# A change to a kernel

A Trainium2 kernel in Tile for eight cores. Each change is traced through the code before it is run; then its result is given, and at the end why.

## The inputs

From the reference program:

~~~python
D_MODEL = 1024
BATCH = 1
SEQ = 512
DEPTH = 2
N_EVEN = (DEPTH + 1) // 2
N_ODD = DEPTH // 2
ROPE_THETA = 10000.0
BLOCK = 128
NORM_EPS = 1e-5
RET_HEADS = 8
RET_DK = D_MODEL // RET_HEADS
RET_DV = D_MODEL // RET_HEADS
RET_QK_WIDTH = RET_HEADS * RET_DK
RET_WIDTH = RET_HEADS * RET_DV
LRU_WIDTH = D_MODEL
LRU_BLOCKS = 8
LRU_BLOCK_DIM = LRU_WIDTH // LRU_BLOCKS
CONV_WIDTH = 4
LRU_C = 8.0
DIFF_HEADS = 8
DIFF_DH = D_MODEL // DIFF_HEADS
DIFF_DV = 2 * DIFF_DH
DIFF_QK_WIDTH = 2 * DIFF_HEADS * DIFF_DH
DIFF_WIDTH = DIFF_HEADS * DIFF_DV
EVEN_IN = 3 * RET_QK_WIDTH + RET_WIDTH + 2 * LRU_WIDTH
EVEN_MIX = RET_WIDTH + LRU_WIDTH
ODD_IN = 2 * DIFF_QK_WIDTH + 2 * DIFF_WIDTH
ODD_MIX = DIFF_WIDTH
DEEPNORM_ALPHA = (2.0 * DEPTH) ** 0.25
DEEPNORM_BETA = (8.0 * DEPTH) ** -0.25
kernel_name = "hybrid_retention_rglru_diffattn_deepnorm"
~~~

The reference program's inputs, by name, type and shape, before any split over the cores:

~~~text
x: bfloat16 [1, 512, 1024]
ev_w_in: bfloat16 [1, 1024, 6144]
ev_conv_w: bfloat16 [1, 4, 1024]
ev_conv_b: bfloat16 [1, 1024]
ev_gate_a_w: bfloat16 [1, 8, 128, 128]
ev_gate_a_b: bfloat16 [1, 1024]
ev_gate_x_w: bfloat16 [1, 8, 128, 128]
ev_gate_x_b: bfloat16 [1, 1024]
ev_lru_lambda: bfloat16 [1, 1024]
ev_ret_gn_g: bfloat16 [1, 1024]
ev_ret_gn_b: bfloat16 [1, 1024]
ev_w_out: bfloat16 [1, 2048, 1024]
ev_ln_g: bfloat16 [1, 1024]
ev_ln_b: bfloat16 [1, 1024]
od_w_in: bfloat16 [1, 1024, 8192]
od_lambda_q1: bfloat16 [1, 128]
od_lambda_k1: bfloat16 [1, 128]
od_lambda_q2: bfloat16 [1, 128]
od_lambda_k2: bfloat16 [1, 128]
od_subln_g: bfloat16 [1, 256]
od_w_out: bfloat16 [1, 2048, 1024]
od_ln_g: bfloat16 [1, 1024]
od_ln_b: bfloat16 [1, 1024]
~~~

## The kernel

This version passes the check below. Lines that stand in the diff are not repeated here, as marked.

~~~python
import math
import ml_dtypes
import numpy as np
import concourse.bass as bass
from concourse import mybir
BF = mybir.dt.bfloat16
F32 = mybir.dt.float32
F16 = mybir.dt.float16
FR = mybir.dt.float32r
I32 = mybir.dt.int32
ALU = mybir.AluOpType
ACT = mybir.ActivationFunctionType
AX = mybir.AxisListType
G8 = [list(range(8))]
ALPHA = 4.0 ** 0.25
LINIT = 0.8 - 0.6 * math.exp(-0.3)
EPS = 1e-5
TINY = 2.0 ** -64
SCALE = 128.0 ** -0.5
MAGIC = float(0x5F3759DF)
C8 = ("core_a", "core_b", "hbm")
def input_shard_spec():
    v = (None, C8)
    return {
        "ev_conv_w": (None, None, C8),
        "ev_conv_b": v,
        "ev_gate_a_w": (None, C8, None, None),
        "ev_gate_a_b": v,
        "ev_gate_x_w": (None, C8, None, None),
        "ev_gate_x_b": v,
        "ev_lru_lambda": v,
        "ev_ret_gn_g": v,
        "ev_ret_gn_b": v,
    }
def _tables():
    s = np.arange(512, dtype=np.float64)
    f = 10000.0 ** (-np.arange(64, dtype=np.float64) / 64)
# ... lines 38 to 44 stand in the diff
    mask = np.where(k <= q, 0.0, -1e30)
    ident = np.eye(128)
    pair = np.where(q % 32 == k % 32, 1.0 / 1024, 0.0)
    hi = np.float32(ml_dtypes.bfloat16(ALPHA))
    lo = np.float32(ml_dtypes.bfloat16(ALPHA - hi))
    asel = np.zeros((128, 2, 2, 32))
    for a in range(2):
        for t in range(32):
            asel[a * 32 + t, a, 0, t] = hi
            asel[a * 32 + t, a, 1, t] = lo
    pack = np.concatenate([ident, mask, perm, pair, asel.reshape(128, 128)], 1).astype(ml_dtypes.bfloat16)
    lg = np.log(1.0 - 2.0 ** (-5.0 - np.arange(8.0)))
    rel = np.arange(512)[None, :] - np.arange(128)[:, None]
    dec = np.where(rel[None] >= 0, np.exp(lg[:, None, None] * np.maximum(rel, 0)[None]), 0.0) * SCALE
    rows = np.zeros((4, 384))
    for j in range(4):
        rows[j, j * 32:(j + 1) * 32] = 1.0
    rows[0, 128:256] = -1.0
    rows[1, 128:256] = 1.0
    rows[0, 256:384] = 1.0
    return pack, trig, dec.astype(np.float16), rows.astype(ml_dtypes.bfloat16)
def kernel(tc, ins, outs):
    nc = tc.nc
    out = outs[0]
    pack_np, trig_np, dec_np, rows_np = _tables()
    pack_d = nc.inline_tensor(pack_np, name="packtab")
    trig_d = nc.inline_tensor(trig_np, name="trigtab")
    dec_d = nc.inline_tensor(dec_np, name="dectab")
    rows_d = nc.inline_tensor(rows_np, name="rowstab")
    pid = nc.sync.partition_id()
    V, S, T, P, SP = nc.vector, nc.scalar, nc.tensor, nc.gpsimd, nc.sync
    with (
        tc.sbuf_pool(name="sb", bufs=1) as sb,
        tc.sbuf_pool(name="wk", bufs=2) as wk,
        tc.psum_pool(name="ps", bufs=2) as ps,
    ):
        def mm(shape=(128, 512), dt=F32):
            return ps.tile(list(shape), dt, name="mm", tag="mm", bufs=2)
        def tp(shape=(128, 512), dt=F32):
            return ps.tile(list(shape), dt, name="tp", tag="tp", bufs=3)
        def sp_(shape=(128, 512), dt=F32):
            return ps.tile(list(shape), dt, name="s", tag="s", bufs=3)
# ... lines 87 to 95 stand in the diff
                         (P, 8, "ev_ret_gn_g"), (P, 9, "ev_ret_gn_b")):
# ... lines 97 to 118 stand in the diff
        for i, nm in enumerate(["ev_ln_g", "ev_ln_b", "od_ln_g", "od_ln_b"]):
            P.dma_start(out=lnr[:, i, :], in_=ins[nm][:, :].rearrange("o (h c) -> (o h) c", h=4))
        lqk = sb.tile([2, 2, 128], BF, name="lqk")
        for i, nm in enumerate(["od_lambda_q1", "od_lambda_q2"]):
            P.dma_start(out=lqk[i:i + 1, 0, :], in_=ins[nm][:, :])
        for i, nm in enumerate(["od_lambda_k1", "od_lambda_k2"]):
            P.dma_start(out=lqk[i:i + 1, 1, :], in_=ins[nm][:, :])
        slr = sb.tile([1, 256], BF, name="slr")
        P.dma_start(out=slr[:], in_=ins["od_subln_g"][:, :])
# ... lines 128 to 162 stand in the diff
        P.tensor_scalar(ah[:, 2, :], ident, ALPHA - hi, None, ALU.mult)
        identh = ah[:, 0, :]
        wz = sb.tile([128, 512], BF, name="wz")
        V.memset(wz[:], 0.0)
        for _ in range(2):
            wp = mm()
            for i in range(4):
                T.matmul(wp[:], lhsT=wz[:, 0:128], rhs=wz[:], start=i == 0, stop=i == 3)
        xT = sb.tile([128, 8, 512], BF, name="xT")
        pc = sb.tile([128, 10], F32, name="pc")
        diag = sb.tile([128, 4, 128], BF, name="diag")
        hp = sb.tile([128, 12], F32, name="hp")
        conv_b, lamc = pc[:, 4:5], pc[:, 7:8]
        def transpose_x(t2):
            for k2 in range(4):
                xp = tp((128, 2, 2, 128), BF)
                for k in range(2):
                    for t in range(2):
                        T.transpose(xp[:, k, t, :], x_sb[:, t2 * 2 + t, (k2 * 2 + k) * 128:(k2 * 2 + k + 1) * 128], ident)
                dst = xT[:, k2 * 2:k2 * 2 + 2, t2 * 256:(t2 + 1) * 256]
                src = xp[:].rearrange("p k t f -> p k (t f)")
                if k2 % 2:
# ... lines 185 to 220 stand in the diff
            S.activation(y, v, ACT.Ln, bias=bias)
            return S.activation(y, y, ACT.Exp, scale=-0.5)
# ... lines 223 to 243 stand in the diff
            T.matmul(gx_ps[:], lhsT=gw[:, 1, :], rhs=xc[:], start=True, stop=True)
            ta = sb.tile([128, 512], F32, name="ta")
# ... lines 246 to 261 stand in the diff
                for t_ in tanhs:
                    after(pre, t_)
# ... lines 264 to 274 stand in the diff
                    S.activation(tz[:, c], tz[:, c], ACT.Ln)
                    S.activation(tz[:, c], tz[:, c], ACT.Exp, scale=0.5)
                (V if a == 0 else P).tensor_tensor(u[:, c], u[:, c], tz[:, c], ALU.mult)
                V.tensor_tensor_scan(hl[:, c], av[:, c], u[:, c], 0.0 if a == 0 else hl[:, 255:256], ALU.mult, ALU.add)
                P.tensor_tensor(mix[a][:, :, 1, :], hl[:, c].rearrange("p (s t) -> p s t", t=32),
                                sgf[:, 1, c].rearrange("p (s t) -> p s t", t=32), ALU.mult)
# ... lines 281 to 294 stand in the diff
            if dve:
                V.tensor_tensor(dst, ra[:], r[:], ALU.add)
            else:
                S.activation(dst, r[:], ACT.Copy, scale=scale)
            yield
        def warm(n):
# ... lines 301 to 317 stand in the diff
            for t in range(2):
                for k in range(8):
                    last = T.matmul(p_[:, t, :], lhsT=xT[:, k, (2 * a + t) * 128:(2 * a + t + 1) * 128], rhs=ew[:, 2, k, :],
                             start=k == 0, stop=k == 7)
            S.copy(vce[:, 2 * a:2 * a + 2, :], p_[:])
            return last
        def retain(a):
            qT = kq[a][:, 1, :]
            st = wk.tile([128, 4, 256], FR, name="st")
            nj = 2 * a + 2
            for j in range(nj):
                n = 128 if j == nj - 1 else 256
                o = 256 - n
                s_ps = sp_()
                T.matmul(s_ps[:, 0:n], lhsT=kq[j // 2][:, 0, (j % 2) * 128:(j % 2 + 1) * 128], rhs=qT[:, o:256], start=True, stop=True)
                d0 = a * 256 + o - j * 128
                i_ = V.tensor_tensor(st[:, j, o:256], s_ps[:, 0:n], dec[:, d0:d0 + n], ALU.mult)
            sts.append(i_)
            yield
            ret = tp((128, 2, 128))
            st6 = wk.tile([128, 2, 6], F32, name="st6")
            mv = wk.tile([128, 2, 2], F32, name="mv")
            for i in range(2):
                for j in range(2 * a + i + 1):
                    T.matmul(ret[:, i, :], lhsT=st[:, j, i * 128:(i + 1) * 128], rhs=vce[:, j, :], start=j == 0, stop=j == 2 * a + i)
            for i in range(2):
                V.bn_stats(st6[:, i, :], ret[:, i, :])
                V.bn_aggr(mv[:, i, :], st6[:, i, :])
            rs = wk.tile([128, 2], F32, name="rs")
            act_rsqrt(rs[:], mv[:, :, 1], epst[:])
            rn = wk.tile([128, 2, 128], F16, name="rn")
            for i in range(2):
                i_ = V.tensor_scalar(rn[:, i, :], ret[:, i, :], mv[:, i, 0:1], rs[:, i:i + 1], ALU.subtract, ALU.mult)
            rns.append(i_)
            yield
            rt = tp((128, 256), F16)
            for i in range(2):
                T.transpose(rt[:, i * 128:(i + 1) * 128], rn[:, i, :], identh)
            rg = wk.tile([128, 256], F32, name="rg")
# ... lines 357 to 369 stand in the diff
            first = None
            for n, (b, r) in enumerate(order):
                if n == 8:
                    yield
                for q in range(4):
                    i_ = T.matmul(z[q * 32:(q + 1) * 32, :], lhsT=m[:, r, b, :], rhs=wo(b, r)[:, q * 256:(q + 1) * 256],
                                  start=False, stop=n == len(order) - 1, tile_position=(0, q * 32))
                    if n == 0 and q == 0:
                        res.append(i_)
        def act_rsqrt2(y, v, scale):
            l_ = S.activation(y, v, ACT.Ln, scale=scale, bias=epst[:])
            e_ = S.activation(y, y, ACT.Exp, scale=-0.5)
            return l_, e_
        def layer_norm(z, gi, dst, res):
            sq = wk.tile([128, 256], BF, name="sq")
            sv = wk.tile([128, 2], F32, name="sv")
            S.activation(sq[:], z[:], ACT.Square, accum_out=sv[:, 1:2])
            V.reduce_sum(sv[:, 0:1], z[:], axis=AX.X)
            yield
            pm = tp((128, 2))
            T.matmul(pm[:], lhsT=pairm[:], rhs=sv[:], start=True, stop=True)
            q4 = wk.tile([128, 4], F32, name="q4")
            V.tensor_copy(q4[:, 0:2], pm[:])
            V.scalar_tensor_tensor(q4[:, 2:3], q4[:, 0:1], q4[:, 0:1], q4[:, 1:2], ALU.mult, ALU.subtract)
            res.extend(act_rsqrt2(q4[:, 3:4], q4[:, 2:3], -1.0))
            zc = wk.tile([128, 256], F32, name="zc")
            V.scalar_tensor_tensor(zc[:], z[:], q4[:, 0:1], lng[:, gi, :], ALU.subtract, ALU.mult)
            V.scalar_tensor_tensor(dst, zc[:], q4[:, 3:4], lng[:, gi + 1, :], ALU.mult, ALU.add)
# ... lines 398 to 414 stand in the diff
            for j in range(2):
                T.transpose(htp[:, j * 4:(j + 1) * 4, :].rearrange("p q t -> p (q t)"), hown[a][:, j * 128:(j + 1) * 128], identh)
            hTo = wk.tile([128, 8, 32], F16, name="hTo")
            S.copy(hTo[:], htp[:])
            with tc.collective(replica_groups=G8, shared_outs=[hT[a][:]], sems=1, stream=a) as cc:
                inc = cc.remote_dma_broadcast_einops(hT[a][:], hTo[:], remote_sem=cc.sems[0], repeat="R p k t -> S p k R t")
                cc.wait_inc(cc.sems[0], inc, acquire=[hT[a][:]])
            yield
        sync = mybir.DependencyClass.Sync
        ln1, ln2 = [], []
        kt = lambda k: (k % 2) * 4 + k // 2
        kTo = sb.tile([128, 2, 512], FR, name="kTo")
        qTo = [sb.tile([128, 2, 256], FR, name=f"qTo{a}") for a in range(2)]
        v2 = sb.tile([128, 4, 256], BF, name="v2")
        gate = sb.tile([128, 4, 256], F32, name="gate")
        mx2 = [sb.tile([128, 8, 2, 32], BF, name=f"mx2{a}") for a in range(2)]
        rmx2 = [sb.tile([128, 8, 2, 32], BF, name=f"rmx2{a}") for a in range(2)]
        def odd_k(a, i, dst):
            p_ = mm((128, 2, 256))
            first = None
            for h in range(2):
                for k in range(8):
                    i_ = T.matmul(p_[:, h, :], lhsT=ow[:, k, i, h * 128:(h + 1) * 128], rhs=hT[a][:, kt(k)].rearrange("p r t -> p (r t)"),
# ... lines 438 to 446 stand in the diff
            for k in range(8):
                if k == 4:
                    yield
                T.matmul(p_[:].rearrange("p a b -> p (a b)"), lhsT=hT[a][:, kt(k), 4 * (t % 2):4 * (t % 2) + 4].rearrange("p r t -> p (r t)"),
                         rhs=ow[:, k, 2:4, :].rearrange("p a b -> p (a b)"), start=k == 0, stop=k == 7)
            th = wk.tile([128, 256], F32, name="th2")
            with tc.issue_after(tset.ins):
                i_ = S.activation(th[:], p_[:, 1, :], ACT.Tanh, scale=0.5)
            S.copy(v2[:, t, :], p_[:, 0, :])
            tanhs.append(i_)
            yield
            V.scalar_tensor_tensor(gate[:, t, :], th[:], 1.0, p_[:, 1, :], ALU.add, ALU.mult)
            P.tensor_tensor(gate[:, t, :], gate[:, t, :], sgr[:], ALU.mult)
            yield
        def soft(t, res):
            n = (t + 1) * 128
            both = []
            if t < 2:
                s_ps = sp_((128, 2, 256))
                sv = [s_ps[:, h, 0:n] for h in range(2)]
            else:
                sv = [sp_()[:, 0:n] for h in range(2)]
            m4 = wk.tile([128, 3, 2], F32, name="m4")
            for h in range(2):
                T.matmul(sv[h], lhsT=qTo[t // 2][:, h, (t % 2) * 128:(t % 2 + 1) * 128], rhs=kTo[:, h, 0:n], start=True, stop=False)
                T.matmul(sv[h][:, t * 128:n], lhsT=ident, rhs=mask, start=False, stop=True)
            if t < 2:
                V.reduce_max(m4[:, 0, :], s_ps[:, :, 0:n], axis=AX.X, negate=True)
            p_ = wk.tile([128, 2, 512], BF, name="p")
            for h in range(2):
                if t >= 2:
                    V.reduce_max(m4[:, 0, h:h + 1], sv[h], axis=AX.X, negate=True)
                S.activation(p_[:, h, 0:n], sv[h], ACT.Exp, bias=m4[:, 0, h:h + 1], accum_out=m4[:, 1, h:h + 1])
            dg = wk.tile([128, 2, 128], BF, name="dg")
            for h in range(2):
                V.reciprocal(m4[:, 2, h:h + 1], m4[:, 1, h:h + 1])
                V.tensor_scalar(dg[:, h, :], ident, m4[:, 2, h:h + 1], None if h == 0 else nlam[:], ALU.mult, *(() if h == 0 else (ALU.mult,)))
            yield
            w_ps = tp()
            for b in range(t + 1):
                for h in range(2):
                    T.matmul(w_ps[:, b * 128:(b + 1) * 128], lhsT=p_[:, h, b * 128:(b + 1) * 128], rhs=dg[:, h, :], start=h == 0, stop=h == 1)
            wT = wk.tile([128, 512], BF, name="wT")
            V.tensor_copy(wT[:, 0:n], w_ps[:, 0:n])
            res.append(wT)
            yield
        def attend(ts, wTs):
            a, m = ts[0] // 2, len(ts)
            o = tp((128, m, 256))
            sq = wk.tile([128, 256], BF, name="sq")
            o4 = wk.tile([128, 4, 2], F32, name="o4")
            for i, t in enumerate(ts):
                for b in range(t + 1):
                    T.matmul(o[:, i, :], lhsT=wTs[i][:, b * 128:(b + 1) * 128], rhs=v2[:, b, :], start=b == 0, stop=b == t)
            for i in range(m):
                S.activation(sq[:], o[:, i, :], ACT.Square, accum_out=o4[:, 0, i:i + 1])
            y = o4[:, 1, 0:m]
            if a == 0:
                vv, t_ = o4[:, 2, 0:m], o4[:, 3, 0:m]
                V.tensor_scalar(vv, o4[:, 0, 0:m], 1.0 / 256, EPS, ALU.mult, ALU.add)
                V.tensor_scalar(y.bitcast(I32), vv.bitcast(I32), -0.5, MAGIC, ALU.mult, ALU.add)
                for _ in range(2):
                    V.tensor_tensor(t_, y, y, ALU.mult)
                    V.scalar_tensor_tensor(t_, t_, -0.5, vv, ALU.mult, ALU.mult)
                    V.scalar_tensor_tensor(y, t_, 1.5, y, ALU.add, ALU.mult)
            else:
                with tc.issue_after(tset2.ins):
                    act_rsqrt2(y, o4[:, 0, 0:m], 1.0 / 256)
            on = wk.tile([128, m, 256], BF, name="on")
            for i, t in enumerate(ts):
                V.scalar_tensor_tensor(on[:, i, :], o[:, i, :], o4[:, 1, i:i + 1], gate[:, t, :], ALU.mult, ALU.mult)
            yield
            for i, t in enumerate(ts):
                ot = tp((128, 2, 4, 32), BF)
                for e in range(2):
                    T.transpose(ot[:, e].rearrange("p s t -> p (s t)"), on[:, i, e * 128:(e + 1) * 128], ident)
                S.copy(mx2[a][:, (t % 2) * 4:(t % 2) * 4 + 4].rearrange("p s e t -> p e s t"), ot[:])
            yield
        ov = out[0].rearrange("(a r t) (q c) -> a q t r c", a=2, t=32, q=4)
        def odd_out(a):
            z = zbank()
            for c in range(2):
                T.matmul(z[:], lhsT=ah[:, 1 + c, :], rhs=hown[a][:], start=c == 0, stop=False)
            yield from out_proj(z, rmx2[a], lambda b, r: wo2[r // 2][:, (r % 2) * 2 + b, :],
                                [(b, r) for r in range(8) for b in range(2)], [])
            oown = wk.tile([128, 256], BF, name="oown")
            with tc.issue_after(tset2.ins):
                yield from layer_norm(z, 2, oown[:], ln2)
            yield
            oall = oboth[:, a]
            with tc.collective(replica_groups=G8, shared_outs=[oall], sems=4, stream=a) as cc:
                inc = [cc.remote_dma_broadcast_einops(oall[h * 32:(h + 1) * 32], oown[h * 32:(h + 1) * 32, :],
                                                      remote_sem=cc.sems[h], repeat="R p f -> S p R f") for h in range(4)]
                for h in range(4):
                    cc.wait_inc(cc.sems[h], inc[h], acquire=[oall[h * 32:(h + 1) * 32]])
# ... lines 542 to 573 stand in the diff
                ls = sb.tile([2, 2], F32, name="ls")
                lsb = sb.tile([2, 128], F32, name="lsb")
                nlam = sb.tile([128, 1], F32, name="nlam")
                sgr = sb.tile([128, 256], F32, name="sgr")
# ... lines 578 to 609 stand in the diff
            next(q0)
            next(q0)
            next(k0)
            tset = S.preload_act_table_set("exp_and_others")
            for l_ in ln1:
                after(tset, l_)
            v = [odd_vg(t) for t in range(4)]
            ws = []
            f = [soft(t, ws) for t in range(4)]
            next(v[0])
            next(q0)
            next(v[0])
            next(v[0])
            next(f[0])
            next(v[1])
            next(v[1])
            next(v[1])
            next(f[1])
            next(k1)
            next(k1)
            next(f[0])
            next(f[1])
            next(q1)
            next(q1)
            next(k1)
            a0 = attend((0, 1), ws)
            next(a0)
            next(v[2])
            next(q1)
            next(v[2])
            next(f[2])
            next(v[3])
# ... lines 642 to 648 stand in the diff
            next(v[2])
            next(f[3])
            next(v[3])
            a1 = [attend((t,), [ws[t]]) for t in (2, 3)]
            next(a1[0])
            next(a1[1])
            g0, g1 = odd_out(0), odd_out(1)
# ... lines 656 to 662 stand in the diff
            warm(3)
            next(g1)
            next(g1)
            next(g1)
            next(g1)
~~~

## The check

Each version is built for the chip and then run in the instruction-level simulator with its race detector on. The run must end, and the outputs must be finite and agree with the reference within bounds. A version can fail by a data race, a semaphore race, a deadlock, NaN or inf, wrong values, a read of memory that it has not written, or a refusal by the build. The simulator fills memory that was never written with NaN and refuses most reads of bytes that still belong to an earlier tile. Tile gives a tile its slot at its first write; tiles of one tag take their slots in the order in which the code first writes them, while other ready work may be reordered; a deadlock over slots is found when the kernel is built.

## Change 1, to the kernel above

~~~diff
--- before.py
+++ after.py
@@ -38,7 +38,7 @@
     ang = f[:, None] * s[None, :]
     cos = np.concatenate([np.cos(ang), np.cos(ang)], 0)
     sin = np.concatenate([np.sin(ang), -np.sin(ang)], 0)
-    trig = np.concatenate([cos, sin], 1).astype(np.float16)
+    trig = np.concatenate([cos[:, :256], sin[:, :256], cos[:, 256:], sin[:, 256:]], 1).astype(np.float16)
     perm = np.zeros((128, 128))
     perm[np.arange(128), (np.arange(128) + 64) % 128] = 1.0
     q, k = np.arange(128)[:, None], np.arange(128)[None, :]
@@ -87,9 +87,7 @@
         x_sb = sb.tile([128, 4, 1024], BF, name="x_sb", tag="big")
         pack = sb.tile([128, 640], BF, name="pack")
         ident, mask = pack[:, 0:128], pack[:, 128:256]
-        S.dma_start(out=pack[:], in_=pack_d[:, :])
-        for t in range(4):
-            (S if t == 2 else SP).dma_start(out=x_sb[:, t, :], in_=ins["x"][0, t * 128:(t + 1) * 128, :])
+        S.dma_start(out=pack[:, 0:128], in_=pack_d[:, 0:128])
         S.preload_act_table_set("natural_log_exp_and_others")
         prow = sb.tile([10, 128], BF, name="prow")
         for e, r, nm in ((S, 7, "ev_lru_lambda"), (P, 4, "ev_conv_b"), (P, 5, "ev_gate_a_b"), (P, 6, "ev_gate_x_b"),
@@ -97,22 +95,32 @@
             e.dma_start(out=prow[r:r + 1, :], in_=ins[nm][:, :])
         S.dma_start(out=prow[0:4, :], in_=ins["ev_conv_w"][0])
         gw = sb.tile([128, 2, 128], BF, name="gw")
-        S.dma_start(out=gw[:, 0, :], in_=ins["ev_gate_a_w"][0, 0])
-        S.dma_start(out=gw[:, 1, :], in_=ins["ev_gate_x_w"][0, 0])
         ew = sb.tile([128, 6, 8, 128], BF, name="ew")
         ewin = ins["ev_w_in"][0].rearrange("(k p) e -> p k e", p=128)
         def load_ew(i):
             SP.dma_start(out=ew[:, i], in_=ewin[:, :, bass.ds(pid * 128 + i * 1024, 128)])
+        trig = sb.tile([128, 2, 2, 256], F16, name="trig")
+        def load_x(t):
+            SP.dma_start(out=x_sb[:, t, :], in_=ins["x"][0, t * 128:(t + 1) * 128, :])
+        def load_trig(a):
+            SP.dma_start(out=trig[:, a], in_=trig_d[:, a * 512:(a + 1) * 512].rearrange("p (c f) -> p c f", c=2))
+        load_x(0)
+        load_x(1)
         load_ew(4)
+        load_x(2)
+        load_x(3)
         load_ew(3)
+        SP.dma_start(out=gw[:, 0, :], in_=ins["ev_gate_a_w"][0, 0])
+        SP.dma_start(out=gw[:, 1, :], in_=ins["ev_gate_x_w"][0, 0])
         load_ew(5)
         load_ew(1)
-        trig = sb.tile([128, 1024], F16, name="trig")
-        SP.dma_start(out=trig[:], in_=trig_d[:, :])
+        load_trig(0)
         load_ew(0)
         load_ew(2)
         dec = sb.tile([128, 512], F16, name="dec")
         SP.dma_start(out=dec[:], in_=dec_d[bass.ds(pid, 1), :, :].rearrange("o p f -> (o p) f"))
+        SP.dma_start(out=pack[:, 128:640], in_=pack_d[:, 128:640])
+        load_trig(1)
         rows = sb.tile([4, 384], BF, name="rows")
         P.dma_start(out=rows[:], in_=rows_d[:, :])
         lnr = sb.tile([4, 4, 256], BF, name="lnr")
@@ -128,35 +136,23 @@
         xown = sb.tile([64, 1024], BF, name="xown")
         for a in range(2):
             SP.dma_start(out=xown[a * 32:(a + 1) * 32, :], in_=ins["x"][0, bass.ds(pid * 32 + a * 256, 32), :])
-        wo1 = [sb.tile([128, 4, 1024], BF, name=f"wo1{j}", tag=f"wo1{j}") for j in range(4)]
-        w1v = ins["ev_w_out"][0].rearrange("(k p) e -> p k e", p=128)
-        for j in (2, 3, 0, 1):
-            for i in range(4):
-                SP.dma_start(out=wo1[j][:, i, :], in_=w1v[:, j * 4 + i, :])
+        wo1 = sb.tile([128, 2, 1024], BF, name="wo1")
+        for b in (1, 0):
+            SP.dma_start(out=wo1[:, b, :], in_=ins["ev_w_out"][0, bass.ds(pid * 128 + b * 1024, 128), :])
         ow = sb.tile([128, 8, 4, 256], BF, name="ow")
-        pre_ow, pre_w2 = {}, {}
+        pre_ow = {}
         owin = ins["od_w_in"][0].rearrange("(k p) e -> p k e", p=128)
         for i in (1, 0, 2, 3):
             for k in (0, 4):
                 pre_ow.setdefault(i, []).append(SP.dma_start(out=ow[:, k:k + 4, i, :], in_=owin[:, k:k + 4, bass.ds(pid * 256 + i * 2048, 256)]))
-        wo2 = [sb.tile([128, 4, 1024], BF, name=f"wo2{j}", tag=f"wo1{j}" if j > 1 else f"wo2{j}") for j in range(4)]
-        w2v = ins["od_w_out"][0].rearrange("(k p) e -> p k e", p=128)
-        for j in range(4):
-            for i in range(4):
-                pre_w2[j, i] = SP.dma_start(out=wo2[j][:, i, :], in_=w2v[:, j * 4 + i, :])
         cr = sb.tile([128, 2, 128], FR, name="cr")
         P.tensor_copy(cr[:, 0, :], ident)
         P.tensor_copy(cr[:, 1, :], pack[:, 256:384])
         identr, permr = cr[:, 0, :], cr[:, 1, :]
         pairm = sb.tile([128, 128], F32, name="pairm")
-        npairm = sb.tile([128, 128], F32, name="npairm")
-        one1 = sb.tile([1, 129], F32, name="one1")
-        P.memset(one1[:, 0:128], 1.0)
-        P.memset(one1[:, 128:129], EPS)
         P.tensor_copy(pairm[:], pack[:, 384:512])
         asel = pack[0:64, 512:640].rearrange("p (a c t) -> p a c t", a=2, c=2)
         ah = sb.tile([128, 3, 128], F16, name="ah")
-        P.tensor_scalar(npairm[:], pack[:, 384:512], -1.0, None, ALU.mult)
         hi = float(np.float16(ALPHA))
         P.tensor_copy(ah[:, 0, :], ident)
         P.tensor_scalar(ah[:, 1, :], ident, hi, None, ALU.mult)
@@ -185,36 +181,24 @@
                     S.copy(dst, src)
                 else:
                     V.tensor_copy(dst, src)
-        transpose_x(0)
-        transpose_x(1)
-        pps = tp((128, 10), BF)
-        T.transpose(pps[:], prow[:], ident[0:10, 0:10])
-        V.tensor_copy(pc[:], pps[:])
-        for k in range(4):
-            V.tensor_scalar(diag[:, k, :], ident, pc[:, k:k + 1], None, ALU.mult)
-        V.scalar_tensor_tensor(hp[:, 0:1], lamc, -1.0, lamc, ALU.mult, ALU.min)
-        S.activation(hp[:, 1:2], hp[:, 0:1], ACT.Exp)
-        sp_ln = S.activation(hp[:, 2:3], hp[:, 1:2], ACT.Ln, bias=1.0)
-        with tc.issue_after(sp_ln.ins):
-            S.preload_act_table_set("exp_and_others")
-        V.tensor_scalar(hp[:, 3:4], lamc, -1.0, 0.0, ALU.mult, ALU.max)
-        V.tensor_tensor(hp[:, 2:3], hp[:, 2:3], hp[:, 3:4], ALU.add)
-        V.tensor_scalar(hp[:, 4:5], hp[:, 2:3], 4.0, None, ALU.mult)
-        V.tensor_scalar(hp[:, 5:6], hp[:, 2:3], -4.0, None, ALU.mult)
-        V.tensor_scalar(hp[:, 6:7], hp[:, 2:3], -8.0, None, ALU.mult)
-        V.tensor_scalar(hp[:, 7:9], pc[:, 5:7], 0.5, None, ALU.mult)
-        V.tensor_scalar(hp[:, 9:11], pc[:, 8:10], 0.5, None, ALU.mult)
-        def rsqrt(*cols):
-            w = [(wk.tile([128, 2], F32, name=f"nt{i}"), y, v) for i, (y, v) in enumerate(cols)]
-            for t, y, v in w:
-                V.tensor_scalar(y.bitcast(I32), v.bitcast(I32), -0.5, MAGIC, ALU.mult, ALU.add)
-            for t, y, v in w:
-                V.tensor_scalar(t[:, 1:2], v, -0.5, None, ALU.mult)
-            for _ in range(2):
-                for t, y, v in w:
-                    V.tensor_scalar(t[:, 0:1], y, y, t[:, 1:2], ALU.mult, ALU.mult)
-                for t, y, v in w:
-                    V.scalar_tensor_tensor(y, t[:, 0:1], 1.5, y, ALU.add, ALU.mult)
+        def small_params():
+          pps = tp((128, 10), BF)
+          T.transpose(pps[:], prow[:], ident[0:10, 0:10])
+          V.tensor_copy(pc[:], pps[:])
+          for k in range(4):
+              V.tensor_scalar(diag[:, k, :], ident, pc[:, k:k + 1], None, ALU.mult)
+          V.scalar_tensor_tensor(hp[:, 0:1], lamc, -1.0, lamc, ALU.mult, ALU.min)
+          S.activation(hp[:, 1:2], hp[:, 0:1], ACT.Exp)
+          sp_ln = S.activation(hp[:, 2:3], hp[:, 1:2], ACT.Ln, bias=1.0)
+          with tc.issue_after(sp_ln.ins):
+              S.preload_act_table_set("exp_and_others")
+          V.tensor_scalar(hp[:, 3:4], lamc, -1.0, 0.0, ALU.mult, ALU.max)
+          V.tensor_tensor(hp[:, 2:3], hp[:, 2:3], hp[:, 3:4], ALU.add)
+          V.tensor_scalar(hp[:, 4:5], hp[:, 2:3], 4.0, None, ALU.mult)
+          V.tensor_scalar(hp[:, 5:6], hp[:, 2:3], -4.0, None, ALU.mult)
+          V.tensor_scalar(hp[:, 6:7], hp[:, 2:3], -8.0, None, ALU.mult)
+          V.tensor_scalar(hp[:, 7:9], pc[:, 5:7], 0.5, None, ALU.mult)
+          V.tensor_scalar(hp[:, 9:11], pc[:, 8:10], 0.5, None, ALU.mult)
         epst = sb.tile([128, 1], F32, name="epst")
         V.memset(epst[:], EPS)
         def act_rsqrt(y, v, bias):
@@ -223,21 +207,32 @@
         def after(later, earlier, cls=mybir.DependencyClass.NoSync):
             tc.add_manual_dep(later.ins, earlier.ins.name, mybir.DependencyInfo(cls, mybir.DependencyReason.DATA), reason="order")
         mix = [sb.tile([128, 8, 2, 32], BF, name=f"mix{a}") for a in range(2)]
-        rmix = [sb.tile([128, 8, 2, 32], BF, name=f"rmix{a}") for a in range(2)]
+        part = [sb.tile([128, 8, 256], BF, name=f"part{a}") for a in range(2)]
+        rpart_ = sb.tile([128, 2, 8, 256], BF, name="rpart", tag="wo23")
+        rpart = [rpart_[:, a] for a in range(2)]
         tanhs, rns, sts = [], [], []
         sgf = sb.tile([128, 2, 512], F32, name="sgf")
-        def lru():
+        xb = sb.tile([128, 515], BF, name="xb")
+        V.memset(xb[:, 0:3], 0.0)
+        def proj_xb(a):
+            p_ = mm((128, 256))
+            for k in range(8):
+                T.matmul(p_[:], lhsT=ew[:, 4, k, :], rhs=xT[:, k, a * 256:a * 256 + 256], start=k == 0, stop=k == 7)
+            V.tensor_copy(xb[:, 3 + a * 256:259 + a * 256], p_[:])
+        def silu(i, w):
             p_ = mm()
             for k in range(8):
-                T.matmul(p_[:], lhsT=ew[:, 4, k, :], rhs=xT[:, k, :], start=k == 0, stop=k == 7)
-            xb = sb.tile([128, 515], BF, name="xb")
-            V.memset(xb[:, 0:3], 0.0)
-            V.tensor_copy(xb[:, 3:515], p_[:])
+                T.matmul(p_[:], lhsT=ew[:, w, k, :], rhs=xT[:, k, :], start=k == 0, stop=k == 7)
+            th = wk.tile([128, 512], F32, name="th", tag="th")
+            tanhs.append(S.activation(th[:], p_[:], ACT.Tanh, scale=0.5))
+            V.scalar_tensor_tensor(sgf[:, i, :], th[:], 1.0, p_[:], ALU.add, ALU.mult)
+        def lru():
             xc_ps = sp_()
             for k in range(4):
                 T.matmul(xc_ps[:], lhsT=diag[:, k, :], rhs=xb[:, k:k + 512], start=k == 0, stop=k == 3)
             xc = sb.tile([128, 512], BF, name="xc")
             S.activation(xc[:], xc_ps[:], ACT.Identity, bias=conv_b)
+            silu(0, 3)
             ga_ps = sp_()
             T.matmul(ga_ps[:], lhsT=gw[:, 0, :], rhs=xc[:], start=True, stop=True)
             gx_ps = sp_()
@@ -246,16 +241,10 @@
             ti = sb.tile([128, 512], BF, name="ti")
             S.activation(ta[:], ga_ps[:], ACT.Tanh, bias=hp[:, 7:8], scale=0.5)
             S.activation(ti[:], gx_ps[:], ACT.Tanh, bias=hp[:, 8:9], scale=0.5)
+            silu(1, 5)
             av = sb.tile([128, 512], F32, name="av")
             a2 = sb.tile([128, 512], F32, name="a2")
             tz = sb.tile([128, 512], F32, name="tz")
-            for i, w in enumerate((3, 5)):
-                p_ = mm()
-                for k in range(8):
-                    T.matmul(p_[:], lhsT=ew[:, w, k, :], rhs=xT[:, k, :], start=k == 0, stop=k == 7)
-                th = wk.tile([128, 512], F32, name="th", tag="th")
-                tanhs.append(S.activation(th[:], p_[:], ACT.Tanh, scale=0.5))
-                V.scalar_tensor_tensor(sgf[:, i, :], th[:], 1.0, p_[:], ALU.add, ALU.mult)
             pre = S.activation(tz[:], ta[:], ACT.Tanh, bias=hp[:, 4:5], scale=hp[:, 4:5])
             with tc.issue_after(pre.ins):
                 pre = S.preload_act_table_set("natural_log_exp_and_others")
@@ -264,11 +253,11 @@
             u = sb.tile([128, 512], F32, name="u")
             V.scalar_tensor_tensor(u[:], ti[:], 1.0, xc[:], ALU.add, ALU.mult)
             hl = sb.tile([128, 512], F32, name="hl")
-            with tc.issue_after(pre.ins):
-                S.activation(a2[:], ta[:], ACT.Exp, bias=hp[:, 6:7], scale=hp[:, 6:7])
-                S.activation(av[:], ta[:], ACT.Exp, bias=hp[:, 5:6], scale=hp[:, 5:6])
             def half(a):
                 c = slice(a * 256, a * 256 + 256)
+                with tc.issue_after(pre.ins):
+                    S.activation(a2[:, c], ta[:, c], ACT.Exp, bias=hp[:, 6:7], scale=hp[:, 6:7])
+                    S.activation(av[:, c], ta[:, c], ACT.Exp, bias=hp[:, 5:6], scale=hp[:, 5:6])
                 V.scalar_tensor_tensor(tz[:, c], a2[:, c], 1.0, tz[:, c], ALU.add, ALU.mult)
                 (V if a == 0 else P).tensor_scalar(tz[:, c], tz[:, c], 0.0625, TINY, ALU.mult, ALU.max)
                 with tc.issue_after(pre.ins):
@@ -281,14 +270,15 @@
             return half
         vce = sb.tile([128, 4, 128], FR, name="vce")
         kq = []
-        def rope(p_, dst, cs, dve, scale=1.0):
-            yield
-            ra = wk.tile([128, 2, 256], FR, name="ra")
-            rb = wk.tile([128, 2, 256], FR, name="rb")
-            V.tensor_tensor(ra[:], p_[:], trig[:, None, cs].broadcast_to([128, 2, 256]), ALU.mult)
-            V.tensor_tensor(rb[:], p_[:], trig[:, None, cs.start + 512:cs.stop + 512].broadcast_to([128, 2, 256]), ALU.mult)
-            yield
-            r = tp((128, 2, 256))
+        def rope(p_, dst, a, dve, scale=1.0):
+            yield
+            n = p_.shape[1]
+            ra = wk.tile([128, n, 256], FR, name="ra", tag=f"ra{n}")
+            rb = wk.tile([128, n, 256], FR, name="rb", tag=f"rb{n}")
+            V.tensor_tensor(ra[:], p_[:], trig[:, None, a, 0, :].broadcast_to([128, n, 256]), ALU.mult)
+            V.tensor_tensor(rb[:], p_[:], trig[:, None, a, 1, :].broadcast_to([128, n, 256]), ALU.mult)
+            yield
+            r = tp((128, n, 256))
             if not dve:
                 T.matmul(r[:], lhsT=identr, rhs=ra[:], start=True, stop=False)
             T.matmul(r[:], lhsT=permr, rhs=rb[:], start=dve, stop=True)
@@ -301,17 +291,13 @@
             d = sp_()
             for i in range(n):
                 T.matmul(d[:], lhsT=wz[:, 0:128], rhs=wz[:], start=i == 0, stop=i == n - 1)
-        def even_kq(a):
-            cs = slice(a * 256, a * 256 + 256)
-            p_ = mm((128, 2, 256))
-            for j, w in enumerate((1, 0)):
-                if j:
-                    yield
-                for k in range(8):
-                    T.matmul(p_[:, j, :], lhsT=ew[:, w, k, :], rhs=xT[:, k, cs], start=k == 0, stop=k == 7)
-            d = sb.tile([128, 2, 256], FR, name=f"kq{a}")
-            kq.append(d)
-            yield from rope(p_, d[:], cs, a == 0)
+        for a in range(2):
+            kq.append(sb.tile([128, 2, 256], FR, name=f"kq{a}"))
+        def even_kq(a, j):
+            p_ = mm((128, 1, 256))
+            for k in range(8):
+                T.matmul(p_[:, 0, :], lhsT=ew[:, (1, 0)[j], k, :], rhs=xT[:, k, a * 256:a * 256 + 256], start=k == 0, stop=k == 7)
+            yield from rope(p_, kq[a][:, j:j + 1, :], a, a == 0)
         def even_v(a):
             cs = slice(a * 256, a * 256 + 256)
             p_ = mm((128, 2, 128))
@@ -357,13 +343,13 @@
             S.activation(rg[:], rt[:], ACT.Identity, scale=hp[:, 9:10], bias=hp[:, 10:11])
             V.tensor_tensor(mix[a][:, :, 0, :], rg[:].rearrange("p (s t) -> p s t", t=32),
                             sgf[:, 0, a * 256:a * 256 + 256].rearrange("p (s t) -> p s t", t=32), ALU.mult)
-            a2a(a, mix[a], rmix[a])
             yield
         def a2a(a, src, dst):
-            with tc.collective(replica_groups=G8, shared_outs=[dst[:]], sems=1, stream=a) as cc:
-                inc = cc.remote_dma_broadcast_einops(dst[:].rearrange("p r b t -> p r (b t)"), src[:].rearrange("p s b t -> p s (b t)"),
-                                                     remote_sem=cc.sems[0], rearrange="R p S f -> S p R f")
-                cc.wait_inc(cc.sems[0], inc, acquire=[dst[:]])
+            with tc.collective(replica_groups=G8, shared_outs=[dst], sems=1, stream=a) as cc:
+                inc = cc.remote_dma_broadcast_einops(dst, src, remote_sem=cc.sems[0], rearrange="R p S f -> S p R f")
+                cc.wait_inc(cc.sems[0], inc, acquire=[dst])
+        def a2a_mix(a):
+            a2a(a, mx2[a][:].rearrange("p s b t -> p s (b t)"), rmx2[a][:].rearrange("p r b t -> p r (b t)"))
         def zbank():
             return ps.tile([128, 256], F32, name="z", tag="mm", bufs=2)
         def out_proj(z, m, wo, order, res):
@@ -398,17 +384,36 @@
         hown = [sb.tile([128, 256], F16, name=f"hown{a}") for a in range(2)]
         hT = [sb.tile([128, 8, 8, 32], F16, name=f"hT{a}") for a in range(2)]
         def even_out(a):
+            zs = [mm((128, 2, 256)) if c < 2 - a else sp_((128, 2, 256)) for c in range(4)]
+            for c in range(4):
+                T.matmul(zs[c][:], lhsT=wz[:, 0:128], rhs=wz[:], start=True, stop=False)
+            for b in (1, 0):
+                for r in range(8):
+                    for q in range(4):
+                        T.matmul(zs[r // 2][q * 32:(q + 1) * 32, r % 2, :], lhsT=mix[a][:, r, b, :], rhs=wo1[:, b, q * 256:(q + 1) * 256],
+                                 start=False, stop=b == 0 and r % 2 == 1, tile_position=(0, q * 32))
+                if b:
+                    yield
+            for c in range(4):
+                dst, src = part[a][:, 2 * c:2 * c + 2, :], zs[c][:]
+                if c % 2:
+                    S.copy(dst, src)
+                else:
+                    V.tensor_copy(dst, src)
+            a2a(a, part[a][:], rpart[a])
+            yield
             z = zbank()
             for c in range(2):
                 for q in range(4):
                     T.matmul(z[q * 32:(q + 1) * 32, :], lhsT=asel[:, a, c, :], rhs=xown[:, q * 256:(q + 1) * 256],
                              start=c == 0, stop=False, tile_position=(0, q * 32))
-            first = []
-            for _ in out_proj(z, rmix[a], lambda b, r: wo1[b * 2 + r // 4][:, r % 4, :], [(b, r) for b in (1, 0) for r in range(8)], first):
-                pass
+            first = None
+            for r in range(8):
+                i_ = T.matmul(z[:], lhsT=ident, rhs=rpart[a][:, r, :], start=False, stop=r == 7)
+                first = first or i_
             if a == 0:
-                for d in pre_ow[1] + pre_ow[0]:
-                    after(d, first[0], sync)
+                for d in pre_ow[2] + pre_ow[3]:
+                    after(d, first, sync)
             yield from layer_norm(z, 0, hown[a][:], ln1)
             yield
             htp = tp((128, 8, 32), F16)
@@ -438,9 +443,9 @@
                                   start=k == 0, stop=k == 7)
                     first = first or i_
             if i == 1:
-                for d in (pre_ow[2] + pre_ow[3]) if a == 0 else list(pre_w2.values()):
-                    after(d, first, sync)
-            yield from rope(p_, dst, slice(a * 256, a * 256 + 256), a == 0 and i == 1, SCALE if i == 0 else 1.0)
+                if a == 1:
+                    load_w2(first)
+            yield from rope(p_, dst, a, a == 0 and i == 1, SCALE if i == 0 else 1.0)
         def odd_vg(t):
             a = t // 2
             p_ = mm((128, 2, 256))
@@ -542,32 +547,45 @@
             for q in range(4):
                 (SP if q % 2 == 0 or a == 0 else S).dma_start(out=ov[a, q], in_=oall[q * 32:(q + 1) * 32])
             yield
-        half = lru()
+        wo2 = []
+        def load_w2(gate_):
+            wo2.extend(sb.tile([128, 4, 1024], BF, name=f"wo2{j}", tag=f"wo2{j}") for j in range(4))
+            w2v = ins["od_w_out"][0].rearrange("(k p) e -> p k e", p=128)
+            for j in range(4):
+                for i in range(4):
+                    after(SP.dma_start(out=wo2[j][:, i, :], in_=w2v[:, j * 4 + i, :]), gate_, sync)
         with tc.manual_schedule(engines={mybir.EngineType.PE}):
-            p0, p1 = even_kq(0), even_kq(1)
+            kr = [[even_kq(a, j) for j in range(2)] for a in range(2)]
             r0, r1, e0, e1 = retain(0), retain(1), even_out(0), even_out(1)
             k0, q0 = odd_k(0, 1, kTo[:, :, 0:256]), odd_k(0, 0, qTo[0][:])
             k1, q1 = odd_k(1, 1, kTo[:, :, 256:512]), odd_k(1, 0, qTo[1][:])
-            next(p0)
-            next(p0)
+            transpose_x(0)
+            proj_xb(0)
+            small_params()
+            transpose_x(1)
+            proj_xb(1)
+            half = lru()
+            next(kr[0][0])
+            next(kr[0][0])
+            next(kr[0][1])
+            next(kr[0][1])
+            next(kr[0][0])
             even_v(0)
-            next(p0)
-            next(p0)
-            next(p1)
+            next(kr[0][1])
+            next(kr[1][0])
             next(r0)
-            next(p1)
+            next(kr[1][0])
+            next(kr[1][1])
             next(r0)
             half(0)
+            next(kr[1][1])
             even_v(1)
-            warm(5)
-            with tc.issue_after(rns[0].ins):
-                next(p1)
+            next(kr[1][0])
+            next(kr[1][1])
+            next(e0)
             next(r0)
-            warm(3)
-            next(p1)
-            warm(2)
+            next(e0)
             next(r1)
-            warm(2)
             with tc.issue_after(sts[1].ins):
                 half(1)
                 lp = sb.tile([2, 128], F32, name="lp")
@@ -578,32 +596,28 @@
                 lng = sb.tile([128, 4, 256], BF, name="lng")
                 P.tensor_copy(lsb[:], rows[0:2, 128:256])
                 P.tensor_tensor(lp[:], lqk[:, 0, :], lqk[:, 1, :], ALU.mult)
-                if True:
-                    for i in range(2):
-                        lg_ps = tp((128, 2, 256))
-                        T.matmul(lg_ps[:], lhsT=rows[:, 0:128], rhs=lnr[:, 2 * i:2 * i + 2, :], start=True, stop=True)
-                        S.copy(lng[:, 2 * i:2 * i + 2, :], lg_ps[:])
-                    sps = tp((128, 256))
-                    T.matmul(sps[:], lhsT=rows[0:1, 256:384], rhs=slr[:], start=True, stop=True)
-                    V.tensor_scalar(sgr[:], sps[:], 0.5 * (1.0 - LINIT), None, ALU.mult)
+                for i in range(2):
+                    lg_ps = tp((128, 2, 256))
+                    T.matmul(lg_ps[:], lhsT=rows[:, 0:128], rhs=lnr[:, 2 * i:2 * i + 2, :], start=True, stop=True)
+                    S.copy(lng[:, 2 * i:2 * i + 2, :], lg_ps[:])
+                sps = tp((128, 256))
+                T.matmul(sps[:], lhsT=rows[0:1, 256:384], rhs=slr[:], start=True, stop=True)
+                V.tensor_scalar(sgr[:], sps[:], 0.5 * (1.0 - LINIT), None, ALU.mult)
                 V.reduce_sum(ls[:, 0:1], lp[:], axis=AX.X)
                 S.activation(ls[:, 1:2], ls[:, 0:1], ACT.Exp)
-                if True:
-                    lps = tp((128, 2))
-                    T.matmul(lps[:, 0:1], lhsT=lsb[:], rhs=ls[:, 1:2], start=True, stop=True)
-                V.tensor_scalar(nlam[:], lps[:, 0:1], -LINIT, None, ALU.add)
-                oboth = sb.tile([128, 2, 8, 256], BF, name="oboth", tag="big")
+            next(r1)
+            next(r1)
+            next(e1)
+            next(e1)
             next(e0)
-            next(r1)
             next(e0)
-            warm(4)
-            next(r1)
-            warm(3)
             next(e0)
-            warm(4)
             next(e1)
-            warm(3)
             next(e1)
+            lps = tp((128, 2))
+            T.matmul(lps[:, 0:1], lhsT=lsb[:], rhs=ls[:, 1:2], start=True, stop=True)
+            V.tensor_scalar(nlam[:], lps[:, 0:1], -LINIT, None, ALU.add)
+            oboth = sb.tile([128, 2, 8, 256], BF, name="oboth", tag="big")
             next(k0)
             next(k0)
             next(e1)
@@ -642,7 +656,7 @@
             next(f[3])
             next(a0)
             next(v[3])
-            a2a(0, mx2[0], rmx2[0])
+            a2a_mix(0)
             with tc.issue_after(tanhs[-1].ins):
                 tset2 = S.preload_act_table_set("natural_log_exp_and_others")
             next(f[2])
@@ -656,7 +670,7 @@
             next(g0)
             next(a1[0])
             next(a1[1])
-            a2a(1, mx2[1], rmx2[1])
+            a2a_mix(1)
             next(g0)
             next(g0)
             next(g0)
~~~

### Trace

1. Hunks in order.
- `trig` columns become cos/sin for tokens 0–255, then cos/sin for 256–511.
- `pack` loads in two parts; x, gate and trig loads move to SP; the trig tile is [128,2,2,256].
- `wo1` shrinks to [128,2,1024]; `wo2` loads move into `load_w2`; `npairm` and `one1` go.
- The parameter block becomes `small_params`; `rsqrt` goes.
- `rmix` is replaced by `part` and `rpart_` (tag "wo23"); `xb` is filled by `proj_xb`, the gates by `silu`.
- The Exp pair moves into `half`; `rope` takes width n; `even_kq` is split by j.
- `a2a` takes APs; `even_out` computes partial products first, exchanges them and sums.
- `odd_k` calls `load_w2`; the PE sequence is rewritten.

2. Trig. `load_trig(a)` takes columns a*512 to a*512+511 and views them as (c f) with c=2. For a=1 that is cos[256:512], then sin[256:512]. `rope` reads `trig[:, None, a, 0, :]` and index 1, broadcast to [128,n,256], the shape of `p_` and `ra`. Both callers pass the token half, so the values match the old slices at `cs.start` and `cs.start+512`.

3. Split `pack`. Who writes columns 128–639 before `permr`, `pairm`, `mask` and `asel` are used? `SP.dma_start(out=pack[:, 128:640], ...)` precedes the `P.tensor_copy` calls in the code, so Tile orders them. `ident` is in columns 0–127, loaded first. Closed.

4. `xb`. The memset writes 0–2, `proj_xb(0)` writes 3–258 and `proj_xb(1)` writes 259–514. The convolution reads k to k+511, reaching 514 at k=3. `proj_xb(0)` needs xT tokens 0–255, which `transpose_x(0)` writes. Every byte has its writer before `lru()`.

5. Activation tables. Does a Tanh escape the ordering of `pre`? Both `silu` calls append to `tanhs` before `for t_ in tanhs: after(pre, t_)`, and `pre` itself starts from the Tanh into `tz`. The moved Exp instructions keep `issue_after(pre.ins)`. `hl[:, 255:256]` is written by `half(0)`, called before `half(1)`. Closed.

6. Meaning of the new product. `ev_w_out` has 2048 rows; `pid*128 + b*1024` selects this core's 128 retention rows (b=0) or LRU rows (b=1), matching `mix[a][:, r, b, :]`. For r=0, q=0 the output is `zs[0][0:32, 0, :]`; for r=5, q=2 it is `zs[2][64:96, 1, :]`; for r=7, q=3 it is `zs[3][96:128, 1, :]`. The copy puts slot r in `part[a][:, r, :]`. After `R p S f -> S p R f`, each core holds eight source blocks in (q t) by 256 layout, the layout of `z`. Summing over r through `ident` gives what sixteen matmuls per quadrant gave before. Rounding partials to bf16 adds error of the order of the existing bf16 operands.

7. Accumulation flags in `zs`. The matmul of `wz` with start=True covers 128 partitions and 512 columns, so the bank is zero with all bits set. Later matmuls use start=False and add. The Trainium skill states that start clears bits over bank × quadrants; no second start enters these banks while their groups are open. Regions with r even never get stop=True. Does that leave a group unfinished? Each quadrant of each bank gets a stop at r odd, b=0, and the skill states that last_mm has no observable effect. Closed.

8. Operand form of that zeroing matmul: out `zs[c][:]` is [128,2,256], rhs `wz[:]` is [128,512]. Both stream 512 columns into 2 KiB, one bank, legal for the engine. Printed matmuls elsewhere give out and rhs the same rank. Whether the builder compares more than the count is not shown; this is a residual risk.

9. The sum into `z`. The `asel` matmuls start each quadrant q at c=0 and write all 256 columns, so eight full-width start=False matmuls add to set bits. `ident` and `rpart` are both bf16.

10. PSUM slots. Tags total 2+3+3 = 8 banks. `e0` takes mm, mm, s, s: the previous mm users are `kr[1][1]` (read by V at its second step) and `even_v(1)` (copied by S), both earlier, and the s tiles of `r0` were consumed by `st`. `r0`'s third step between the halves of `e0` needs only tp. `r1` then takes four s tiles in turn; `e0`'s two are freed by copies written earlier. `e1` takes one mm and three s, after `r1` consumed its own. `e0`'s `zbank()` takes an mm slot and `e1`'s `z` another; `e0`'s is released in its fourth step. No holder waits for a later PE instruction.

11. Generator counts. Each `kr` has three yields and gets three `next`. `r0` and `r1` get three each. `even_out` yields five times: after b=1, after the exchange, inside `layer_norm`, after it, after the broadcast. `e0` gets 2+3 and `e1` gets 2+2+1. `sts[1]` exists when used, since `next(r1)` precedes it. `mix[0][:, :, 0, :]` is written by `r0`'s third step before `e0`'s b=0 trip, and `mix[1]` fully before `e1`.

12. `rpart_` and `wo2[3]` share tag "wo23", bufs=1. Sizes: 2·8·256·2 = 8192 and 4·1024·2 = 8192 bytes. Could peers still write `rpart` when the `wo2[3]` DMA lands? The last `rpart[1]` read is in `e1`'s third step, behind `wait_inc`. `load_w2` is called in `k1`, after that, so the slot must first be released by those matmuls. `odd_out` reads `wo2` only from `g0` on, after the list is filled.

13. Gates. `pre_ow[2]` and `[3]` wait on `e0`'s first `rpart` matmul, which needs no `ow`; `odd_vg` reads them later. `ow[1]` and `ow[0]` load freely into their own tile. `wo2` DMAs wait on `k1`'s first matmul, which reads only `ow` and `hT`. No cycle appears.

14. Exchange. `part[a]` is written once and never reused. The halves of `rpart_` go on streams 0 and 1, and each use takes its own `sems=1`. `a2a_mix` merges (b t), adjacent dims of 32-element rows, so the bytes are the same.

15. Space. wo1/wo2 and exchange buffers were 48+2 KiB; now they are 4+32+8 = 44 KiB. `ra1`/`rb1` add 4 KiB, while `npairm` and `one1` go. Growth is nil.

16. Weighing. No race, cycle or unwritten read was found. The riskiest new access is the remote write into the slot shared by `rpart_` and `wo2[3]`; `cc.wait_inc(cc.sems[0], inc, acquire=[dst])`, with the `e1` reads ahead of `load_w2(first)`, closes it. What remains is the rank difference of step 8, a possible build refusal that nothing printed supports. The forecast is a pass.

Verdict before the run: it passes the check (chance of passing: 77 in 100).

### Result

The version passed the check.

## Why change 1 passed

A near version deadlocked:

~~~text
concourse.bass_interp.DeadlockException: Deadlock detected!
Tile mm_658 (needed by I-669, InstMatmult from kernel.py::391) is waiting for a slot of tag 'mm' (without tag= or offset=, a tile's tag is its name) of pool 'ps' (bufs=2); all of that tag's slots are held by mm_657, z_636.
If the tiles on a line above must be live at the same time, raise bufs= for their tag or give some of them another tag.
Core 0, ins I-670, InstMatmult from kernel.py::391 deadlocked waiting for instruction I-669, InstMatmult from kernel.py::391 to start in instruction I-670
[cut]
~~~

From that version to this one:

~~~diff
--- before.py
+++ after.py
@@ -385,10 +385,12 @@
         hT = [sb.tile([128, 8, 8, 32], F16, name=f"hT{a}") for a in range(2)]
         def even_out(a):
-            zs = [mm((128, 2, 256)) if c < 2 else sp_((128, 2, 256)) for c in range(4)]
+            zs = [mm((128, 2, 256)) if c < 2 - a else sp_((128, 2, 256)) for c in range(4)]
+            for c in range(4):
+                T.matmul(zs[c][:], lhsT=wz[:, 0:128], rhs=wz[:], start=True, stop=False)
             for b in (1, 0):
                 for r in range(8):
                     for q in range(4):
                         T.matmul(zs[r // 2][q * 32:(q + 1) * 32, r % 2, :], lhsT=mix[a][:, r, b, :], rhs=wo1[:, b, q * 256:(q + 1) * 256],
-                                 start=b == 1, stop=b == 0, tile_position=(0, q * 32))
+                                 start=False, stop=b == 0 and r % 2 == 1, tile_position=(0, q * 32))
                 if b:
                     yield
@@ -606,8 +608,10 @@
             next(r1)
             next(r1)
-            next(e0)
             next(e1)
             next(e1)
             next(e0)
+            next(e0)
+            next(e0)
+            next(e1)
             next(e1)
             lps = tp((128, 2))
~~~

The place most likely to break is the "mm" tag, which has two slots (`bufs=2`). The deciding rule is that a tile's first write waits until a slot of its tag is free; the message names the waiting tile and the two holders.

In the near version `next(e0)` came before `next(e1)`, so `e0` allocated its `z` (z_636) first. Its last reader, `V.scalar_tensor_tensor(zc[:], z[:], ...)`, needs `pm`, a matmul of the following `next(e0)`, which the PE order placed after both `e1` steps. `c < 2` gave `e1` two "mm" tiles: mm_657 took the other slot, and mm_658 waited for z_636, whose release stood behind it on PE.

Now both `next(e1)` calls come first, and the third and fourth `next(e0)` are adjacent, so no "mm" tile is first written while `z` waits. `c < 2 - a` also limits `e1` to one "mm" tile. Either edit alone likely breaks this cycle (not run). The second hunk also gives `e0` and `e1` a fifth `next` each: with the near version's four, the last step of `even_out`, which writes `hT`, would never have been traced.

The first hunk also cures a value fault behind the deadlock (not run). With `start=b == 1`, odd r cleared the bits of even r in the same bank and quadrants, so the b=0 matmul of an even r would overwrite its b=1 term. The Trainium skill's PSUM page says start clears the whole bank × quadrants. The `wz` matmul now clears once.

On a chip. No chip run of this version is shown, and a pass in the simulator leaves that open.

The trace in hindsight. The forecast was right. Step 10 decided it, with one "mm" tile for `e1` and `e0`'s `z` released in its fourth step; step 7 closed the flag risk.

Step 10 is false at "No holder waits for a later PE instruction". `e0`'s `z` waits for `pm` in the next `next(e0)`, and `zs` is held from b=1 to b=0. What holds is that no "mm" or "s" first write stands in those gaps that needs a held slot.

Step 1 is false at "x, gate and trig loads move to SP". The trig load was already on SP, as were three of four x loads.

The pass settles step 8's doubt about the ranks of the `wz` matmul. Step 16's main risk, the shared slot, was sound but not the near fault.

To carry over. When generators interleave on a fixed PE order, list for each PSUM tag the first writes between a tile's allocation and its last reader, and check that none needs a held slot. When two accumulation groups are open at once in the same bank × quadrant, check that only one start falls there.
